# Two layers of feed-forward, gated convolution and matrix-memory recurrence

A Trainium2 kernel in raw Bass, and a series of changes to it. Each change is traced through the code, then its result is given.

The kernel runs two layers over 256 prompt tokens and 8 samples, with the residual kept in SBUF as eight tiles of 128 rows. SP streams weight chunks into four ring slots. The scalar engine writes a rounded hi half of each chunk and the vector engine the lo remainder. The PE multiplies the halves into one of two PSUM pairs, and the scalar or vector engine evacuates them. The pool engine loads the per-sample matrix states, which are scaled, updated and stored while later weight groups run. Semaphores with running counts order the engines' work: `split_hi`, `split_lo` and `chunk_done` for the ring, `pair_free` for PSUM, and separate counts for norms, tokens, heads and stores.

## The inputs

The reference program's inputs, by name, type and shape:

~~~text
x_prompt: float32 [1, 256, 1024]
x_sample: float32 [8, 1, 1024]
state_conv: float32 [2, 8, 2, 1024]
state_mlstm_c: float32 [2, 8, 4, 256, 512]
state_mlstm_n: float32 [2, 8, 4, 256]
state_mlstm_m: float32 [2, 8, 4]
g_ffn1: float32 [2, 1024]
w_ffn1_gu: float32 [2, 1024, 5632]
w_ffn1_down: float32 [2, 2816, 1024]
g_mix: float32 [2, 1024]
w_in: float32 [2, 1024, 11272]
w_conv: float32 [2, 3, 1024]
b_igate: float32 [2, 4]
b_fgate: float32 [2, 4]
g_head: float32 [2, 2048]
w_proj_a: float32 [2, 1024, 1024]
w_proj_b: float32 [2, 2048, 1024]
w_out: float32 [2, 1024, 1024]
g_ffn2: float32 [2, 1024]
w_ffn2_gu: float32 [2, 1024, 5632]
w_ffn2_down: float32 [2, 2816, 1024]
g_final: float32 [1024]
~~~

## The kernel

This version passes the check below. Parts that the changes do not touch are left out, as marked.

~~~python
import concourse.bass as bass
from concourse import mybir
from contextlib import ExitStack
F32 = mybir.dt.float32
F32R = mybir.dt.float32r
ACT = mybir.ActivationFunctionType
ALU = mybir.AluOpType
P = 128
DEPTH = 2
D = 1024
NP, NS = 256, 8
T = NP + NS
H, DK, DV = 4, 256, 512
D_FF = 2816
EPS = 1e-6
KT = D // P
FT = D_FF // P
VT_TILES = H * DV // P
VPH = DV // P
KPH = DK // P
GATE_COL = 3 * D + 2 * H * DK + 2 * H * DV
SLOTS = 4
CK = 4
GW = 2 * P
CHUNK = CK * GW
FFN_PAIRS = D_FF // GW
DOWN_CHUNKS = -(-FT // CK)
DOWN_GROUPS = D // GW
C_DOWN = FFN_PAIRS * 4
FFN_CHUNKS = C_DOWN + DOWN_CHUNKS * DOWN_GROUPS
FFN_GROUPS = 2 * FFN_PAIRS + DOWN_GROUPS
UNIT_GROUPS = D // GW
C_IN = FFN_CHUNKS
C_PA = C_IN + 11 * UNIT_GROUPS * 2
C_PB = C_PA + 4 * 2
C_WO = C_PB + 4 * 4
C_FFN2 = C_WO + 4 * 2
CHUNKS = C_FFN2 + FFN_CHUNKS
G_IN = FFN_GROUPS
G_PA = G_IN + 11 * UNIT_GROUPS
G_PB = G_PA + 4
G_WO = G_PB + 4
G_FFN2 = G_WO + 4
GROUPS = G_FFN2 + FFN_GROUPS
assert CHUNKS % SLOTS == 0 and C_IN % SLOTS == 0 and GROUPS % 2 == 0 and G_IN % 2 == 0
SCRATCH = 2048
AHEAD = 3
U_GB, U_GC, U_XA, U_Q, U_K, U_V, U_O = 0, 1, 2, 3, 4, 5, 7
ORDER_G = {name: G_IN + UNIT_GROUPS * n for n, name in enumerate(["q", "k", "v0", "v1", "gc", "xa", "gb", "o0", "o1", "ga", "gm"])}
PAR_FFN1, PAR_MIX, PAR_FFN2, PAR_CONV, PAR_HEAD, PARS = 0, 8, 16, 24, 48, 64
OP_NORM1, OP_NORM2, OP_YA, OP_MIX, OP_NORM3, OPS = 0, 8, 16, 24, 32, 40
SM_AW, SM_S, SM_N, SM_CV, SM_END = 0, 16, 112, 176, 304
NORMS = 3
def build_program(nc, x_prompt, x_sample, state_conv, state_c, state_n, state_m, g_ffn1, w_gu1, w_dn1,
                  g_mix, w_in, w_conv, b_i, b_f, g_head, w_pa, w_pb, w_out, g_ffn2, w_gu2, w_dn2, g_final,
                  y_prompt, y_sample, conv_p, c_p, n_p, m_p, conv_s, c_s, n_s, m_s):
    with ExitStack() as ctx:
        def sb(name, shape, dt=F32):
            return ctx.enter_context(nc.sbuf_tensor(name, shape, dt))
        def sem(name):
            return ctx.enter_context(nc.semaphore(name))
        X = sb("residual", [P, KT, T])
# ... lines 63 to 68 left out
        QK = sb("q_k", [P, 2 * KT, T])
        GA, GM = QK[:, 0:KT, :], QK[:, KT:2 * KT, :]
        VH = sb("v_heads", [P, VT_TILES, T])
        k_tok = sb("k_tokens", [P, 2, H * DK])
        v_tok = sb("v_tokens", [P, 2, H * DV])
        U = sb("conv_input", [P, KT, T])
        C = [sb(f"c_state{i}", [P, KPH, DV]) for i in range(2)]
# ... lines 76 to 80 left out
        val2 = sb("value_tmp2", [P, 2, T])
        sq = sb("squares", [P, 2, T])
        sq_sum = sb("square_sums", [P, 2, T])
        rstd = sb("rstd", [P, T])
        stage = sb("stage", [P, 2, DV])
        ident = sb("identity", [P, P])
        ones = sb("ones", [P, P])
        causal = sb("causal_limit", [P, NP])
        eps = sb("eps", [P, 1])
        pick = sb("pick_sample", [P, NS], F32R)
        par = sb("parameters", [P, DEPTH * PARS + KT])
        bias_i = sb("bias_i", [H, DEPTH])
        bias_f = sb("bias_f", [H, DEPTH])
        wg = sb("gate_weights", [P, KT, 2 * H])
        wg_h = sb("gate_weights_hi", [P, KT * 36 + P - 36], F32R)
        wg_l = sb("gate_weights_lo", [P, KT * 36 + P - 36], F32R)
        rows = sb("head_rows", [H, 2, NP])
        aw = sb("a_w_rows", [H, 2, NP])
        s_rows = sb("sample_rows", [H, 3, NS])
# ... lines 100 to 141 left out
        ps = ctx.enter_context(nc.psum_tensor("psum", [P, 8, 512], F32))
        pair = [ps[:, 0:2, 0:T], ps[:, 2:4, 0:T]]
        V_BANK, S_BANK, T_BANK = 4, 5, 6
# ... lines 145 to 147 left out
        den_p = ps[:, S_BANK, 256:512]
        np_ps = ps[:, S_BANK, 160:160 + H * KPH]
        npt_ps = ps[0:H * KPH, S_BANK, 256:256 + P]
        w_loaded = [sem(f"w_loaded{i}") for i in range(SLOTS)]
        split_hi = sem("split_hi")
        split_lo = sem("split_lo")
        chunk_done = sem("chunk_done")
        pair_free = [sem("pair0_free"), sem("pair1_free")]
        const_ready = sem("const_ready")
        passed = sem("passed")
        prep_loaded = sem("prep_loaded")
        prep_tr = sem("prep_transposed")
        prep_copied = sem("prep_copied")
        small_loaded = sem("small_loaded")
        sq_ready = sem("sq_ready")
        sums_ready = sem("sums_ready")
        norm_sum = sem("norm_sum")
        norm_root = sem("norm_root")
        operand_val = sem("operand_val")
# ... lines 167 to 217 left out
        y_copied = sem("y_copied")
        stored = sem("stored")
        m_stored = sem("m_stored")
        stage_stored = [sem("stage_stored0"), sem("stage_stored1")]
        n_stored = sem("n_stored")
        SMALL_LOADS = 5
        STAGE_STORES = H + 1
        PREP_LOADS = 3 + DEPTH * 5 + 3
        block = ctx.enter_context(nc.Block())
        def own_step(eng):
            eng.sem_inc(passed, 1)
        @block.sync
        def _(sp):
            def load(l, c, slot, dst, src):
                sp.wait_ge(split_lo, l * CHUNKS + c + 1)
                own_step(sp)
                sp.dma_start(dst, src).then_inc(w_loaded[slot], 16)
            def rows_of(w, l, k0, n, col):
                return w[bass.ds(l, 1), k0 * P:(k0 + n) * P, bass.ds(col, GW)].rearrange(
                    "a (k p) n -> p (a k) n", p=P)
            def to(slot, n=CK):
                return raw[slot][:, 0:n * GW].rearrange("p (k n) -> p k n", n=GW)
            def ffn(l, base, w_gu, w_dn):
                with sp.Fori(0, FFN_PAIRS) as i:
                    for j in range(4):
                        load(l, i * 4 + (base + j), j, to(j),
                             rows_of(w_gu, l, CK * (j % 2), CK, i * GW + (j // 2) * D_FF))
                with sp.Fori(0, DOWN_GROUPS // 2) as i:
                    for j in range(2 * DOWN_CHUNKS):
                        k0 = CK * (j % DOWN_CHUNKS)
                        n = min(CK, FT - k0)
                        load(l, i * (2 * DOWN_CHUNKS) + (base + C_DOWN + j), j % SLOTS, to(j % SLOTS, n),
                             rows_of(w_dn, l, k0, n, i * (2 * GW) + GW * (j // DOWN_CHUNKS)))
            def unit(l, c0, col):
                for j in range(8):
                    load(l, c0 + j, j % SLOTS, to(j % SLOTS), rows_of(w_in, l, CK * (j % 2), CK, col + GW * (j // 2)))
            with sp.Fori(0, DEPTH) as l:
                ffn(l, 0, w_gu1, w_dn1)
                with sp.Fori(0, 4) as i:
                    unit(l, i * 8 + C_IN, i * D + U_Q * D)
                unit(l, C_IN + 32, U_GC * D)
                unit(l, C_IN + 40, U_XA * D)
                unit(l, C_IN + 48, U_GB * D)
                with sp.Fori(0, 2) as i:
                    unit(l, i * 8 + (C_IN + 56), i * D + U_O * D)
                with sp.Fori(0, 2) as i:
                    unit(l, i * 8 + (C_IN + 72), i * D + (GATE_COL + 2 * H))
                with sp.Fori(0, 2) as i:
                    for j in range(4):
                        load(l, i * 4 + (C_PA + j), j, to(j), rows_of(w_pa, l, CK * (j % 2), CK, i * (2 * GW) + GW * (j // 2)))
                with sp.Fori(0, 4) as i:
                    for j in range(4):
                        load(l, i * 4 + (C_PB + j), j, to(j), rows_of(w_pb, l, CK * j, CK, i * GW))
                with sp.Fori(0, 2) as i:
                    for j in range(4):
                        load(l, i * 4 + (C_WO + j), j, to(j), rows_of(w_out, l, CK * (j % 2), CK, i * (2 * GW) + GW * (j // 2)))
                ffn(l, C_FFN2, w_gu2, w_dn2)
        @block.gpsimd
        def _(pool):
            pool.memset(ident[:, :], 0.0)
            pool.memset(causal[:, :], 0.0)
            pool.memset(eps[:, :], EPS)
            pool.drain()
            pool.affine_select(out=ident[:, :], in_=ident[:, :], compare_op=ALU.not_equal, fill=1.0, base=0,
                               pattern=[[-1, P]], channel_multiplier=1)
            pool.affine_select(out=causal[:, :], in_=causal[:, :], compare_op=ALU.is_ge, fill=-1e30, base=0,
                               pattern=[[1, NP]], channel_multiplier=-1)
            pool.memset(wg_h[:, :].bitcast(F32), 0.0)
            pool.memset(wg_l[:, :].bitcast(F32), 0.0).then_inc(const_ready, 1)
            with pool.Fori(0, DEPTH) as l:
                pool.wait_ge(chunk_done, l * CHUNKS + C_IN)
                own_step(pool)
                pool.memset(v_rows[:, :].bitcast(F32), 0.0).then_inc(v_zero, 1)
                def load_c(n, s, b, h):
                    pool.wait_ge(num_done, l * (NS * H) + (n + 1))
                    pool.wait_ge(c_stored[s], l * (16 * NS * H // 2) + (n - s) * 8)
                    pool.dma_start(C[s][:, :, :], state_c[bass.ds(l, 1), b, bass.ds(h, 1)].rearrange(
                        "x y (kt p) v -> p (x y kt) v", p=P)).then_inc(c_loaded[s], 16)
                with pool.Fori(0, H) as h:
                    for g in range(4):
                        for s in range(2):
                            load_c(h * 8 + (2 * g + s), s, g + 4 * s, h)
        def act_split(act, l, c, slot):
            act.wait_ge(w_loaded[slot], l * (16 * CHUNKS // SLOTS) + (c - slot) * 4 + 16)
            act.activation(hi[slot][:, :], raw[slot][:, :], ACT.Copy).then_inc(split_hi, 1)
        def dve_split(dve, l, c, slot):
            dve.wait_ge(split_hi, l * CHUNKS + c + 1)
            dve.tensor_tensor(lo[slot][:, :], raw[slot][:, :], hi[slot][:, :].bitcast(F32),
                              ALU.subtract).then_inc(split_lo, 1)
        def token_dst(t):
            n, dst = (t, k_tok) if t < 4 else (t - 4, v_tok)
            return dst[:, n % 2, (n // 2) * 512:(n // 2 + 1) * 512]
        @block.scalar
        def _(act):
            def ahead(l, c, j):
                act.wait_ge(chunk_done, l * CHUNKS + c)
                act_split(act, l, c + AHEAD, (j + AHEAD) % SLOTS)
            def wait_group(l, c_end):
                act.wait_ge(chunk_done, l * CHUNKS + c_end)
            for s in range(2):
                act.dma_start(x_rows[:, s, :], x_prompt[0, s * P:(s + 1) * P, :]).then_inc(prep_loaded, 16)
            act.dma_start(xs_rows, x_sample[:, 0, :]).then_inc(prep_loaded, 16)
            for i in range(DEPTH):
                for off, n, src in ((PAR_FFN1, 8, g_ffn1[i]), (PAR_MIX, 8, g_mix[i]), (PAR_FFN2, 8, g_ffn2[i]),
                                    (PAR_CONV, 24, w_conv[i].rearrange("j d -> (j d)")), (PAR_HEAD, 16, g_head[i])):
                    at = i * PARS + off
                    act.dma_start(par_rows[at:at + n, :], src.rearrange("(t p) -> t p", p=P)).then_inc(prep_loaded, 16)
            act.dma_start(gf_rows, g_final.rearrange("(t p) -> t p", p=P)).then_inc(prep_loaded, 16)
            act.dma_start(bias_i[:, :], b_i.rearrange("l h -> h l"), allow_slow_non_contiguous=True).then_inc(prep_loaded, 16)
            act.dma_start(bias_f[:, :], b_f.rearrange("l h -> h l"), allow_slow_non_contiguous=True).then_inc(prep_loaded, 16)
            norm_n = [0]
            def squares(l, q, g=None):
                n = norm_n[0]
                norm_n[0] += 1
                if g is None:
                    act.wait_ge(prep_copied, 4)
                else:
                    act.wait_ge(pair_free[g % 2], l * (GROUPS // 2) + (g // 2 + 1))
                if q >= 2:
                    act.wait_ge(sums_ready, l * (3 * NORMS) + (n // 4 * 3 + q - 1))
                dst = sq if q else sq_sum
                act.activation(dst[:, :, :], X[:, 2 * q:2 * q + 2, :], ACT.Square).then_inc(sq_ready, 1)
            def norm_root_of(l, n, scale=1.0 / D):
                act.wait_ge(norm_sum, l * NORMS + (n + 1))
                act.activation(rstd[:, :], ps[:, 7, 0:T], ACT.Sqrt, bias=eps[:, 0:1], scale=scale).then_inc(norm_root, 1)
            def norm_hi(l, n):
                for q in range(4):
                    act.wait_ge(operand_val, l * (4 * NORMS) + (4 * n + q + 1))
                    act.activation(A_h[:, 2 * q:2 * q + 2, :], (val, val2)[q % 2][:, :, :], ACT.Copy).then_inc(operand_hi, 1)
            def ffn(l, which, c0, g0):
                with act.Fori(0, FFN_PAIRS) as i:
                    for j in range(4):
                        ahead(l, i * 4 + (c0 + j), j)
                        if j == 1:
                            wait_group(l, i * 4 + (c0 + 2))
                            act.activation(act_tmp[:, :, :], pair[0], ACT.Silu).then_inc(pair_free[0], 1)
                    act.wait_ge(pair_free[1], l * (GROUPS // 2) + (i + (g0 // 2 + 1)))
                    act.activation(G_h[:, bass.ds(i * 2, 2), :], val[:, :, :], ACT.Copy).then_inc(hidden_hi, 1)
                for g in range(DOWN_GROUPS):
                    for j in range(DOWN_CHUNKS):
                        c = c0 + C_DOWN + g * DOWN_CHUNKS + j
                        if c + AHEAD < CHUNKS:
                            ahead(l, c, c)
                    squares(l, g, g0 + 2 * FFN_PAIRS + g)
            act.wait_ge(const_ready, 1)
            for q in range(4):
                squares(0, q)
            norm_n[0] = 0
            with act.Fori(0, DEPTH) as l:
                def l1(c=0):
                    return l + (1 + c)
                act.wait_ge(chunk_done, l * CHUNKS)
                act.dma_start(n_old[:, :], state_n[bass.ds(l, 1)].rearrange("a b h k -> (a b h) k")).then_inc(small_loaded, 16)
                act.dma_start(m_old[:, :], state_m[bass.ds(l, 1)].rearrange("a b h -> h (a b)"), allow_slow_non_contiguous=True).then_inc(small_loaded, 16)
                act.wait_ge(prep_tr, 4)
                act.dma_start(conv_rows, state_conv[bass.ds(l, 1)].rearrange("a b j d -> (a b j) d")).then_inc(small_loaded, 16)
# ... lines 374 to 395 left out
                act.activation(s_rows[:, :, :], s_rows[:, :, :], ACT.Exp).then_inc(gate_exps, 1)
                act.dma_start(m_p[bass.ds(l, 1), 0, :].rearrange("a h -> h a"), rows[:, 1, NP - 1:NP], allow_slow_non_contiguous=True).then_inc(m_stored, 16)
                act.dma_start(m_s[bass.ds(l, 1)].rearrange("a b h -> h (a b)"), m_new[:, :], allow_slow_non_contiguous=True).then_inc(m_stored, 16)
                def unit(c0, evac, sample=lambda g, s: None, last=lambda g: None):
                    for g in range(4):
                        for j in range(2):
                            sample(g, j)
                            ahead(l, c0 + 2 * g + j, 2 * g + j)
                        wait_group(l, c0 + 2 * g + 2)
                        evac(g)
                        last(g)
                with act.Fori(0, 2) as i:
                    unit(i * 8 + C_IN, lambda g: act.activation(
                        QK[:, bass.ds(i * 8 + 2 * g, 2), :], pair[g % 2], ACT.Copy).then_inc(pair_free[g % 2], 1))
                act.wait_ge(small_copied, l1())
                with act.Fori(0, 2) as i:
                    unit(i * 8 + (C_IN + 16), lambda g: act.activation(
                        VH[:, bass.ds(i * 8 + 2 * g, 2), :], pair[g % 2], ACT.Copy).then_inc(pair_free[g % 2], 1))
                def scale_c(n, s, b, h):
                    act.wait_ge(c_loaded[s], l * (16 * NS * H // 2) + (n - s) * 8 + 16)
                    act.activation(C[s][:, :, :], C[s][:, :, :], ACT.Copy,
                                   scale=s_bc[:, bass.ds(h, 1), 0, b:b + 1].rearrange("p a c -> p (a c)")).then_inc(c_scaled, 1)
                def store_c(n, s, b, h):
                    act.wait_ge(c_new, l * (NS * H) + (n + 1))
                    act.dma_start(c_s[bass.ds(l, 1), b, bass.ds(h, 1)].rearrange("x y (kt p) v -> p (x y kt) v", p=P),
                                  C[s][:, :, :]).then_inc(c_stored[s], 16)
                def samples(i, h0):
                    def step(g, s):
                        scale_c((i + h0) * 8 + (2 * g + s), s, g + 4 * s, i + h0)
                        if s:
                            store_c((i + h0) * 8 + 2 * g, 0, g, i + h0)
                    return step, lambda g: store_c((i + h0) * 8 + (2 * g + 1), 1, g + 4, i + h0)
                def token_copy(t):
                    if t % 2 == 0:
                        act.wait_ge(tr_done, l * 16 + (t + 1))
                        act.activation(token_dst(t), ps[:, T_BANK + t % 2, :], ACT.Copy).then_inc(tr_free[t % 2], 1)
                def v_row_hi(t):
                    act.wait_ge(v_zero, l1())
                    act.wait_ge(tr_done, l * 16 + (t + 1))
                    act.activation(v_rows[0:NS, (t - 12) * 512:(t - 11) * 512], ps[0:NS, T_BANK + t % 2, :],
                                   ACT.Copy).then_inc(v_hi, 1)
                def head_exps(h):
                    act.wait_ge(decay_arg, l * H + (h + 1))
                    act.activation(decay, decay, ACT.Exp)
                    act.activation(exp_m, ps[:, T_BANK + 1, 256:512], ACT.Exp, scale=-1.0).then_inc(decay_ready, 1)
                def head_square(h):
                    act.wait_ge(av_read, l * H + (h + 1))
                    if h == 0:
                        for s in range(2):
                            act.wait_ge(stage_stored[s], l * (16 * STAGE_STORES))
                    act.activation(stage[:, :, :].rearrange("p a (b t) -> p (a b) t", b=2),
                                   VH[:, VPH * h:VPH * h + VPH, 0:NP], ACT.Square).then_inc(head_sq, 1)
                def head_roots(h):
                    act.wait_ge(head_sum, l * H + (h + 1))
                    act.activation(head_r, den_p, ACT.Sqrt, bias=eps[:, 0:1], scale=1.0 / DV).then_inc(head_root, 1)
                def l1_last(i):
                    if i < 3:
# ... lines 453 to 464 left out
                def nothing(g):
                    pass
                unit(C_IN + 32, lambda g: act.activation(U[:, 2 * g:2 * g + 2, :], pair[g % 2], ACT.Copy)
                     .then_inc(pair_free[g % 2], 1), last=l1_last)
                unit(C_IN + 40, nothing, last=lambda g: l1_last(4 + g))
                unit(C_IN + 48, nothing, last=lambda g: l1_last(8 + g))
                act.wait_ge(n_out_ready, l1())
                for h in range(H):
                    act.dma_start(n_s[bass.ds(l, 1), :, h, :].rearrange("a b k -> (a b) k"),
                                  n_out[h * NS:(h + 1) * NS, :]).then_inc(n_stored, 16)
                for n in range(2 * H):
                    act.wait_ge(cp_copied, l * (2 * H) + (n + 1))
                    act.dma_start(c_p[bass.ds(l, 1), 0, n // 2, (n % 2) * P:(n % 2 + 1) * P, :].rearrange("a p v -> p (a v)"),
                                  stage[:, n % 2, :]).then_inc(stage_stored[n % 2], 16)
                act.wait_ge(npt_copied, l1())
                act.dma_start(n_p[bass.ds(l, 1), 0].rearrange("a h (kt p) -> (a h kt) p", p=P), np_row).then_inc(n_stored, 16)
                act.wait_ge(tail_copied, l1())
                act.dma_start(conv_p[bass.ds(l, 1), 0].rearrange("a r d -> (a r) d"),
                              stage[0:2, :, :].rearrange("p a b -> p (a b)")).then_inc(stage_stored[0], 16)
                act.dma_start(conv_s[bass.ds(l, 1), :, 1, :].rearrange("a b d -> (a b) d"),
                              stage[2:2 + NS, :, :].rearrange("p a b -> p (a b)")).then_inc(stage_stored[1], 16)
                def gate_evac(dst):
                    def evac(g):
                        act.activation(dst(g), pair[g % 2], ACT.Sigmoid).then_inc(pair_free[g % 2], 1)
                    return evac
                act.wait_ge(n_stored, l * (16 * (H + 1)) + 16 * (H + 1))
                with act.Fori(0, 2) as i:
                    def o_evac(g):
                        act.wait_ge(b_ready, l * 9 + (i * 4 + g))
                        act.activation(act_tmp[:, :, :], pair[g % 2], ACT.Sigmoid).then_inc(pair_free[g % 2], 1)
                    unit(i * 8 + (C_IN + 56), o_evac, *samples(i, 0))
                with act.Fori(0, 2) as i:
                    unit(i * 8 + (C_IN + 72), gate_evac(lambda g: QK[:, bass.ds(i * 8 + 2 * g, 2), :]), *samples(i, 2))
                with act.Fori(0, 2) as i:
                    for j in range(4):
                        ahead(l, i * 4 + (C_PA + j), j)
                act.wait_ge(hs_sum, l1())
                act.activation(r_den[:, :, :], den_s, ACT.Sqrt, bias=eps[:, 0:1], scale=1.0 / DV).then_inc(hs_root, 1)
                with act.Fori(0, 4) as i:
                    for j in range(4):
# ... lines 505 to 511 left out
                ffn(l, 1, C_FFN2, G_FFN2)
                norm_n[0] = 0
            norm_root_of(DEPTH, 0)
            for s in range(3):
                act.wait_ge(y_copied, 2 * (s + 1))
                dst, n = ((y_prompt[0, 0:P, :], P), (y_prompt[0, P:2 * P, :], P), (y_sample[:, 0, :], NS))[s]
                act.dma_start(dst, y_rows[0:n, s, :]).then_inc(stored, 16)
            act.wait_ge(stored, 16 * 3)
            act.wait_ge(small_loaded, DEPTH * 16 * SMALL_LOADS)
            act.wait_ge(m_stored, DEPTH * 16 * 2)
            for s in range(2):
                act.wait_ge(stage_stored[s], DEPTH * 16 * STAGE_STORES)
            act.wait_ge(n_stored, DEPTH * 16 * (H + 1))
            for s in range(2):
                act.wait_ge(c_stored[s], DEPTH * 16 * NS * H // 2)
        @block.vector
        def _(dve):
            TT, STT, TS = dve.tensor_tensor, dve.scalar_tensor_tensor, dve.tensor_scalar
            norm_n = [0]
            def ahead(l, c, j):
                dve_split(dve, l, c + AHEAD, (j + AHEAD) % SLOTS)
            def wait_group(l, c_end):
                dve.wait_ge(chunk_done, l * CHUNKS + c_end)
            def add_squares(l, q):
                n = norm_n[0]
                norm_n[0] += 1
                dve.wait_ge(sq_ready, l * (4 * NORMS) + (n + 1))
                if q:
                    if q > 1:
                        dve.wait_ge(sums_ready, l * (3 * NORMS) + (n // 4 * 3 + q - 1))
                    TT(sq_sum[:, :, :], sq_sum[:, :, :], sq[:, :, :], ALU.add).then_inc(sums_ready, 1)
            def norm_scale(l, n, off):
                dve.wait_ge(norm_root, l * NORMS + (n + 1))
                dve.reciprocal(rstd[:, :], rstd[:, :])
                dve.drain()
                def lo_of(q):
                    dve.wait_ge(operand_hi, l * (4 * NORMS) + (4 * n + q + 1))
                    TT(A_l[:, 2 * q:2 * q + 2, :], (val, val2)[q % 2][:, :, :], A_h[:, 2 * q:2 * q + 2, :].bitcast(F32),
                       ALU.subtract).then_inc(operand_ready, 2)
# ... lines 551 to 560 left out
            def par_at(l, c):
                return par[:, bass.ds(l * PARS + c, 1)]
            def ffn(l, which, c0, g0):
                with dve.Fori(0, FFN_PAIRS) as i:
                    for j in range(4):
                        ahead(l, i * 4 + (c0 + j), j)
                    wait_group(l, i * 4 + (c0 + 4))
                    dve.wait_ge(pair_free[0], l * (GROUPS // 2) + (i + (g0 // 2 + 1)))
                    TT(val[:, :, :], act_tmp[:, :, :], pair[1], ALU.mult).then_inc(pair_free[1], 1)
                    dve.wait_ge(hidden_hi, l * (2 * FFN_PAIRS) + (i + (which * FFN_PAIRS + 1)))
                    TT(G_l[:, bass.ds(i * 2, 2), :], val[:, :, :], G_h[:, bass.ds(i * 2, 2), :].bitcast(F32),
                       ALU.subtract).then_inc(hidden_ready, 1)
                for g in range(DOWN_GROUPS):
                    for j in range(DOWN_CHUNKS):
                        c = c0 + C_DOWN + g * DOWN_CHUNKS + j
                        if c + AHEAD < CHUNKS:
                            ahead(l, c, c)
                    wait_group(l, c0 + C_DOWN + (g + 1) * DOWN_CHUNKS)
                    STT(X[:, 2 * g:2 * g + 2, :], pair[g % 2], 0.5, X[:, 2 * g:2 * g + 2, :],
                        ALU.mult, ALU.add).then_inc(pair_free[g % 2], 1)
                    add_squares(l, g)
            dve.memset(ones[:, :], 1.0).then_inc(split_lo, SLOTS)
            dve.wait_ge(const_ready, 1)
            TT(pick[:, :], ident[:, 0:NS], ident[:, 32:32 + NS], ALU.add).then_inc(prep_copied, 1)
            dve.wait_ge(prep_tr, 1)
            dve.tensor_copy(par[:, :], ps[:, 4, 0:DEPTH * PARS + KT])
            for s in range(3):
                dve.wait_ge(prep_tr, s + 2)
                n = P if s < 2 else NS
                for half in range(2):
                    ins = dve.tensor_copy(X[:, 4 * half:4 * half + 4, s * P:s * P + n],
                                          ps[:, 2 * (s % 2) + half, 0:4 * n].rearrange("p (k t) -> p k t", k=4))
                ins.then_inc(prep_copied, 1)
            dve.drain()
            for q in range(4):
                add_squares(0, q)
            norm_n[0] = 0
            with dve.Fori(0, DEPTH) as l:
                def l1(c=0):
                    return l + (1 + c)
# ... lines 601 to 629 left out
                dve.drain()
                dve.wait_ge(m_stored, l * 32)
                TS(rows[:, 0, :], gate_mx, -1.0, None, ALU.mult)
                TT(rows[:, 1, :], gate_b, gate_mx, ALU.add)
# ... lines 634 to 638 left out
                def unit(c0, evac, sample=lambda g, s: None, last=lambda g: None):
                    for g in range(4):
                        for j in range(2):
                            sample(g, j)
                            ahead(l, c0 + 2 * g + j, 2 * g + j)
                        if evac:
                            wait_group(l, c0 + 2 * g + 2)
                            evac(g)
                        last(g)
# ... lines 648 to 668 left out
                def sample_state(n, s, b, h):
                    dve.wait_ge(c_scaled, l * (NS * H) + (n + 1))
                    dve.wait_ge(vbc_done, l * (NS * H) + (n + 1))
                    for kt in range(KPH):
                        w = wk_s[:, bass.ds(h, 1), kt, b:b + 1].rearrange("p a c -> p (a c)")
                        ins = STT(C[s][:, kt, :], ps[:, V_BANK, :], w, C[s][:, kt, :], ALU.mult, ALU.add)
                    ins.then_inc(c_new, 1)
                def samples(i, h0):
                    return lambda g, s: sample_state((i + h0) * 8 + (2 * g + s), s, g + 4 * s, i + h0)
                def token_copy(t):
                    if t % 2 == 1:
                        dve.wait_ge(tr_done, l * 16 + (t + 1))
                        dve.tensor_copy(token_dst(t), ps[:, T_BANK + t % 2, :]).then_inc(tr_free[t % 2], 1)
                def v_row_lo(t):
                    dve.wait_ge(v_hi, l * 4 + (t - 11))
                    cols = slice((t - 12) * 512, (t - 11) * 512)
                    TT(v_rows[32:32 + NS, cols], ps[0:NS, T_BANK + t % 2, :], v_rows[0:NS, cols].bitcast(F32),
                       ALU.subtract).then_inc(tr_free[t % 2], 1)
# ... lines 687 to 711 left out
                def head_norm(h):
                    dve.wait_ge(head_root, l * H + (h + 1))
                    dve.reciprocal(head_r, head_r)
                    dve.drain()
                    for v in range(VPH):
                        t = VH[:, VPH * h + v, 0:NP]
                        TT(t, t, head_r, ALU.mult)
# ... lines 719 to 742 left out
                def xa_evac(g):
                    TT(U[:, 2 * g:2 * g + 2, :], U[:, 2 * g:2 * g + 2, :], pair[g % 2], ALU.mult).then_inc(pair_free[g % 2], 1)
                    dve.drain()
                    dve.tensor_copy(u_keep[:, 2 * g:2 * g + 2, :], U[:, 2 * g:2 * g + 2, NP - 2:T])
# ... lines 747 to 778 left out
                    def o_evac(g):
                        tile = i * 8 + 2 * g
                        dve.wait_ge(pair_free[g % 2], l * (GROUPS // 2) + (i * 2 + (ORDER_G["o0"] // 2 + g // 2 + 1)))
                        for f in range(2):
                            w = par[:, bass.ds(l * PARS + (i * 8 + (PAR_HEAD + 2 * g + f)), 1)]
                            STT(val[:, f, 0:NP], act_tmp[:, f, 0:NP], w,
                                VH[:, bass.ds(tile + f, 1), 0:NP].rearrange("p a t -> p (a t)"), ALU.mult, ALU.mult)
                            TS(gate_s[:, bass.ds(tile + f, 1), :].rearrange("p a b -> p (a b)"), act_tmp[:, f, NP:T], w, None, ALU.mult)
                        dve.drain()
                        dve.tensor_copy(B_h[:, bass.ds(tile, 2), 0:NP], val[:, :, 0:NP])
                        dve.drain()
                        TT(B_l[:, bass.ds(tile, 2), 0:NP], val[:, :, 0:NP], B_h[:, bass.ds(tile, 2), 0:NP].bitcast(F32),
                           ALU.subtract).then_inc(b_ready, 1)
# ... lines 792 to 811 left out
                def pa_evac(g):
                    dst = GA[:, bass.ds(i * 4 + 2 * g, 2), :]
                    TT(dst, dst, pair[g % 2], ALU.mult).then_inc(pair_free[g % 2], 1)
# ... lines 815 to 832 left out
                def mix(g, idx):
                    TT(val[:, :, :], GM[:, idx, :], pair[g % 2], ALU.mult).then_inc(pair_free[g % 2], 1)
                    dve.drain()
                    TT(val[:, :, :], val[:, :, :], GA[:, idx, :], ALU.add)
                    dve.drain()
                    dve.tensor_copy(A_h[:, idx, :], val[:, :, :])
                    dve.drain()
                    TT(A_l[:, idx, :], val[:, :, :], A_h[:, idx, :].bitcast(F32), ALU.subtract).then_inc(operand_ready, 2)
# ... lines 841 to 866 left out
        def _(pe):
            def product(l, c, slot, n, out, src_h, src_l, k0, first, last, then=None):
# ... lines 869 to 871 left out
                for f in range(2):
                    cols = slice(f * P, (f + 1) * P)
                    for k in range(n):
# ... lines 875 to 877 left out
                        ins = pe.matmul(out[:, f, :], w_l[:, k, cols], src_h[:, k0 + k, :], start=False, stop=z)
                ins.then_inc(chunk_done, 1)
            def group_free(l, g2, p):
                pe.wait_ge(pair_free[p], l * (GROUPS // 2) + g2)
            def operand(l, n):
                pe.wait_ge(operand_ready, l * OPS + n)
            def norm_sums(l, n):
                pe.wait_ge(sums_ready, l * (3 * NORMS) + 3 * (n + 1))
                for f in range(2):
                    ins = pe.matmul(ps[:, 7, 0:T], ones[:, :], sq_sum[:, f, :], start=f == 0, stop=f == 1)
                ins.then_inc(norm_sum, 1)
            def ffn(l, which, c0, g0, op):
                with pe.Fori(0, FFN_PAIRS) as i:
                    for g in range(2):
# ... lines 892 to 906 left out
            pe.transpose(ps[:, 4, 0:P], par_rows, ident[:, :])
            pe.transpose(ps[:, 4, P:P + KT], gf_rows, ident[0:KT, 0:KT]).then_inc(prep_tr, 1)
            for s in range(3):
                n = P if s < 2 else NS
                if s == 2:
                    pe.wait_ge(prep_copied, 2)
                for k in range(KT):
                    src = x_rows[:, s, k * P:(k + 1) * P] if s < 2 else xs_rows[:, k * P:(k + 1) * P]
                    ins = pe.transpose(ps[:, 2 * (s % 2) + k // 4, (k % 4) * n:(k % 4 + 1) * n], src, ident[0:n, 0:n])
                ins.then_inc(prep_tr, 1)
            pe.wait_ge(prep_copied, 4)
            pe.transpose(ps[0:KT, 4, 0:KT], gf_rows[:, 0:KT], ident[0:KT, 0:KT]).then_inc(num_done, 2)
            with pe.Fori(0, DEPTH) as l:
                def l1(c=0):
                    return l + (1 + c)
# ... lines 922 to 932 left out
                ins.then_inc(gates_done, 1)
                def unit(c0, g0, before=lambda g, s: None, after=lambda g, s: None, end=lambda g: None):
                    for g in range(4):
                        for j in range(2):
                            before(g, j)
                            if j == 0:
                                group_free(l, g0 + g // 2, g % 2)
                            product(l, c0 + 2 * g + j, (2 * g + j) % SLOTS, CK, pair[g % 2], A_h, A_l, CK * j, j == 0, j == 1)
                            after(g, j)
                        end(g)
                with pe.Fori(0, 2) as i:
                    unit(i * 8 + C_IN, i * 2 + G_IN // 2)
                pe.wait_ge(gate_exps, l1())
                pe.wait_ge(small_loaded, l * (16 * SMALL_LOADS) + 16 * SMALL_LOADS)
                own_step(pe)
                for kind in range(2):
                    for st in range(2):
                        at = SM_AW + kind * 8 + st * 4
                        pe.transpose(ps[:, T_BANK, at:at + H], aw[:, kind, st * P:(st + 1) * P], ident[0:H, 0:H])
                for h in range(H):
                    at = SM_S + 24 * h
                    pe.matmul(ps[:, T_BANK, at:at + 24], ident[0:H, h:h + 1].broadcast_to([H, P]),
                              s_rows[:, :, :], start=True, stop=True)
                for kt in range(KPH):
# ... lines 957 to 964 left out
                def tokens(t):
                    if t < 2:
                        pe.wait_ge(small_copied, l1())
                    pe.wait_ge(tr_free[t % 2], l * 8 + t // 2)
                    for x in range(4):
                        if t < 4:
# ... lines 971 to 978 left out
                def scores(h):
                    if h == 0:
                        for p in range(2):
                            pe.wait_ge(tr_free[p], l * 8 + 8)
                    else:
                        pe.wait_ge(av_read, l * H + h)
# ... lines 985 to 993 left out
                def values(h):
                    pe.wait_ge(score_ready, l * H + (h + 1))
                    if h:
                        pe.wait_ge(head_root, l * H + h)
                    for v in range(VPH + 1):
                        out = den_p if v == VPH else ps[:, T_BANK + v // 2, (v % 2) * NP:(v % 2 + 1) * NP]
                        for st in range(2):
                            w = ones[:, :] if v == VPH else v_tok[:, st, h * DV + v * P:h * DV + (v + 1) * P]
                            ins = pe.matmul(out[:, st * P:NP], w, score[:, st * NP:st * NP + NP - st * P],
                                            start=st == 0, stop=st == 1)
                    ins.then_inc(av_done, 1)
                def head_sums(h):
                    pe.wait_ge(head_sum_ready, l * H + (h + 1))
                    pe.matmul(den_p, ones[:, :], decay[:, 0:NP], start=True, stop=True).then_inc(head_sum, 1)
                def broadcast_v(n, b, h):
                    pe.wait_ge(c_new, l * (NS * H) + n)
                    pe.matmul(ps[:, V_BANK, :], pick[:, b:b + 1].broadcast_to([P, P]),
                              v_rows[:, bass.ds(h * DV, DV)], start=True, stop=True).then_inc(vbc_done, 1)
                def numerator(n, s, b, h):
                    pe.wait_ge(c_new, l * (NS * H) + (n + 1))
                    for v in range(VPH):
                        for kt in range(KPH):
                            out = num_s[:, bass.ds(h, 1), v, b:b + 1].rearrange("p a c -> p (a c)")
                            q = q_s[:, bass.ds(h, 1), kt, b:b + 1].rearrange("p a c -> p (a c)")
                            ins = pe.matmul(out, C[s][:, kt, v * P:(v + 1) * P], q, start=kt == 0, stop=kt == KPH - 1)
                    ins.then_inc(num_done, 1)
                def sample_den():
                    pe.wait_ge(qn_ready, l1())
                    pe.matmul(den_s, ones[:, :], qn_sum[:, :, :], start=True, stop=True)
                    for kt in range(KPH):
                        ins = pe.transpose(n_rows_ps[:, kt * P:(kt + 1) * P], n_new[:, kt, :, :].rearrange("p h b -> p (h b)"), ident[:, :])
                    ins.then_inc(den_done, 1)
                def samples(i, h0):
                    return (lambda g, s: broadcast_v((i + h0) * 8 + (2 * g + s), g + 4 * s, i + h0),
                            lambda g, s: numerator((i + h0) * 8 + (2 * g + s), s, g + 4 * s, i + h0))
                def l1_end(i):
                    if i == 0:
                        for p in range(2):
                            pe.wait_ge(pair_free[p], l * (GROUPS // 2) + ORDER_G["gc"] // 2)
                    if i < 4:
                        for t in range(4 * i, 4 * i + 4):
# ... lines 1035 to 1060 left out
                pe.wait_ge(np_copied, l1())
                pe.transpose(npt_ps, np_col[:, :], ident[:, :]).then_inc(npt_done, 1)
                pe.wait_ge(cp_copied, l * (2 * H) + 2 * H)
                for k in range(KT):
# ... lines 1065 to 1070 left out
                with pe.Fori(0, 2) as i:
                    for g in range(2):
                        group_free(l, i + G_PA // 2, g)
                        for j in range(2):
                            operand(l, OP_YA + CK * (j + 1))
                            product(l, i * 4 + (C_PA + 2 * g + j), 2 * g + j, CK, pair[g], A_h, A_l, CK * j, j == 0, j == 1)
                pe.wait_ge(hs_sum_ready, l1())
                pe.matmul(den_s, ones[:, :], h_sum[:, :, :], start=True, stop=True).then_inc(hs_sum, 1)
                pe.wait_ge(b_ready, l * 9 + 9)
                own_step(pe)
                with pe.Fori(0, 2) as i:
                    for g in range(2):
                        group_free(l, i + G_PB // 2, g)
                        for j in range(4):
                            product(l, i * 8 + (C_PB + 4 * g + j), j, CK, pair[g], B_h, B_l, CK * j, j == 0, j == 3)
                with pe.Fori(0, 2) as i:
                    for g in range(2):
                        group_free(l, i + G_WO // 2, g)
                        for j in range(2):
# ... lines 1090 to 1095 left out
            for s in range(3):
                n = P if s < 2 else NS
                for half in range(2):
                    if s:
                        pe.wait_ge(y_copied, 2 * (s - 1) + half + 1)
                    else:
                        pe.wait_ge(norm_root, DEPTH * NORMS + 1)
                    for k in range(4):
                        ins = pe.transpose(ps[0:n, T_BANK + half, k * P:(k + 1) * P], U[:, 4 * half + k, s * P:s * P + n], ident[:, :])
                    ins.then_inc(y_tr, 1)
INPUTS = ["x_prompt", "x_sample", "state_conv", "state_mlstm_c", "state_mlstm_n", "state_mlstm_m",
          "g_ffn1", "w_ffn1_gu", "w_ffn1_down", "g_mix", "w_in", "w_conv", "b_igate", "b_fgate", "g_head",
          "w_proj_a", "w_proj_b", "w_out", "g_ffn2", "w_ffn2_gu", "w_ffn2_down", "g_final"]
OUTPUTS = [(1, NP, D), (NS, 1, D), (DEPTH, 1, 2, D), (DEPTH, 1, H, DK, DV), (DEPTH, 1, H, DK), (DEPTH, 1, H),
           (DEPTH, NS, 2, D), (DEPTH, NS, H, DK, DV), (DEPTH, NS, H, DK), (DEPTH, NS, H)]
def kernel(**inputs):
# ... lines 1112 to 1116 left out
    for name in INPUTS:
        a = np.ascontiguousarray(inputs[name])
        arrays[f"in_{name}"] = a
        args.append(nc.dram_tensor(f"in_{name}", a.shape, mybir.dt.from_np(a.dtype), kind="ExternalInput").ap())
    for i, shape in enumerate(OUTPUTS):
        args.append(nc.dram_tensor(f"out_{i}", shape, F32, kind="ExternalOutput").ap())
# ... lines 1123 to 1126 left out
~~~

## The check

Each version is built for the chip and then run in the instruction-level simulator with its race detector on. The run must end, and the outputs must be finite and agree with the reference within bounds. A version can fail by a data race (a PSUM bank conflict among them), a semaphore race, a deadlock, NaN or inf, wrong values, a read of memory that it has not written, or a refusal by the build. The simulator fills memory that was never written with NaN and refuses most reads of bytes that still belong to an earlier tile.

## Change 1, to the kernel above

~~~diff
--- before.py
+++ after.py
@@ -310,10 +310,10 @@
         @block.scalar
         def _(act):
             def ahead(l, c, j):
-                act.wait_ge(chunk_done, l * CHUNKS + c)
+                act.wait_ge(chunk_done, 1 + l * CHUNKS + c)
                 act_split(act, l, c + AHEAD, (j + AHEAD) % SLOTS)
             def wait_group(l, c_end):
-                act.wait_ge(chunk_done, l * CHUNKS + c_end)
+                act.wait_ge(chunk_done, 1 + l * CHUNKS + c_end)
             for s in range(2):
                 act.dma_start(x_rows[:, s, :], x_prompt[0, s * P:(s + 1) * P, :]).then_inc(prep_loaded, 16)
             act.dma_start(xs_rows, x_sample[:, 0, :]).then_inc(prep_loaded, 16)
@@ -332,7 +332,7 @@
                 if g is None:
                     act.wait_ge(prep_copied, 4)
                 else:
-                    act.wait_ge(pair_free[g % 2], l * (GROUPS // 2) + (g // 2 + 1))
+                    act.wait_ge(pair_free[g % 2], 1 + l * (GROUPS // 2) + (g // 2 + 1))
                 if q >= 2:
                     act.wait_ge(sums_ready, l * (3 * NORMS) + (n // 4 * 3 + q - 1))
                 dst = sq if q else sq_sum
@@ -351,7 +351,7 @@
                         if j == 1:
                             wait_group(l, i * 4 + (c0 + 2))
                             act.activation(act_tmp[:, :, :], pair[0], ACT.Silu).then_inc(pair_free[0], 1)
-                    act.wait_ge(pair_free[1], l * (GROUPS // 2) + (i + (g0 // 2 + 1)))
+                    act.wait_ge(pair_free[1], 1 + l * (GROUPS // 2) + (i + (g0 // 2 + 1)))
                     act.activation(G_h[:, bass.ds(i * 2, 2), :], val[:, :, :], ACT.Copy).then_inc(hidden_hi, 1)
                 for g in range(DOWN_GROUPS):
                     for j in range(DOWN_CHUNKS):
~~~

The scalar engine's waits on `chunk_done` in `ahead` and `wait_group`, and on `pair_free` in `squares` and `ffn`, each ask for a count higher by one. Two things are to be checked: whether `chunk_done` can reach each awaited count with the chunks already split, and whether `pair_free[1]` can reach the count awaited in `ffn` before `hidden_hi` is raised.

Each `product` ends in `ins.then_inc(chunk_done, 1)`. With `AHEAD = 3`, `ahead` for chunk c splits chunk c + 3 and now needs c + 1 products, the last of them on chunk c. Chunks up to c + 2 come before it in split order, so that count needs nothing behind the wait. At `j == 1` in the first pair, `wait_group` needs three products, the last on chunk 2, while hi halves already reach chunk 4. These counts are reachable.

In layer 0's first pair the vector engine multiplies `act_tmp` by `pair[1]` and raises `pair_free[1]` from 0 to 1. It then waits for `hidden_hi` to be 1. The scalar engine raises `hidden_hi` with its copy into `G_h`, which stands behind the `pair_free[1]` wait, now for 2. The second increment belongs to the vector engine's next trip, beyond its `hidden_hi` wait. Each engine waits for the other.

`squares` has a like circle: it asks `pair_free[0]` for 13 against 12 while `add_squares` awaits `sq_ready`. It follows all eleven trips, so the pair loop stops first.

Verdict: it deadlocks.

Result: the version deadlocked.

~~~text
DeadlockException: Deadlock detected!
simulate(): machine quiescent with 40 timeline(s) still parked — deadlock:
  core 0 I-10552: parked on SemWait { wait: SyncWait { sync_type: semaphore, id: 108, ant_name: Some("pair1_free"), wait_mode: sem_ge_reg, wait_value: None, wait_reg: Some("Activation_tmp_1630") }, receive_overhead_ns: 4 }
  core 0 I-10720: parked on SemWait { wait: SyncWait { sync_type: semaphore, id: 122, ant_name: Some("hidden_hi"), wait_mode: sem_ge_reg, wait_value: None, wait_reg: Some("DVE_tmp_3618") }, receive_overhead_ns: 11 }
  core 0 I-116: parked on SemWait { wait: SyncWait { sync_type: semaphore, id: 105, ant_name: Some("split_lo"), wait_mode: sem_ge_reg, wait_value: None, wait_reg: Some("SP_tmp_113") }, receive_overhead_ns: 0 }
[cut]
~~~

## Change 2, to the kernel above

~~~diff
--- before.py
+++ after.py
@@ -87,7 +87,7 @@
         ones = sb("ones", [P, P])
         causal = sb("causal_limit", [P, NP])
         eps = sb("eps", [P, 1])
-        pick = sb("pick_sample", [P, NS], F32R)
+        pick = sb("pick_sample", [40, NS], F32R)
         par = sb("parameters", [P, DEPTH * PARS + KT])
         bias_i = sb("bias_i", [H, DEPTH])
         bias_f = sb("bias_f", [H, DEPTH])
@@ -224,13 +224,10 @@
         STAGE_STORES = H + 1
         PREP_LOADS = 3 + DEPTH * 5 + 3
         block = ctx.enter_context(nc.Block())
-        def own_step(eng):
-            eng.sem_inc(passed, 1)
         @block.sync
         def _(sp):
             def load(l, c, slot, dst, src):
                 sp.wait_ge(split_lo, l * CHUNKS + c + 1)
-                own_step(sp)
                 sp.dma_start(dst, src).then_inc(w_loaded[slot], 16)
             def rows_of(w, l, k0, n, col):
                 return w[bass.ds(l, 1), k0 * P:(k0 + n) * P, bass.ds(col, GW)].rearrange(
@@ -286,8 +283,7 @@
             pool.memset(wg_l[:, :].bitcast(F32), 0.0).then_inc(const_ready, 1)
             with pool.Fori(0, DEPTH) as l:
                 pool.wait_ge(chunk_done, l * CHUNKS + C_IN)
-                own_step(pool)
-                pool.memset(v_rows[:, :].bitcast(F32), 0.0).then_inc(v_zero, 1)
+                pool.memset(v_rows[0:40, :].bitcast(F32), 0.0).then_inc(v_zero, 1)
                 def load_c(n, s, b, h):
                     pool.wait_ge(num_done, l * (NS * H) + (n + 1))
                     pool.wait_ge(c_stored[s], l * (16 * NS * H // 2) + (n - s) * 8)
@@ -581,7 +577,7 @@
                     add_squares(l, g)
             dve.memset(ones[:, :], 1.0).then_inc(split_lo, SLOTS)
             dve.wait_ge(const_ready, 1)
-            TT(pick[:, :], ident[:, 0:NS], ident[:, 32:32 + NS], ALU.add).then_inc(prep_copied, 1)
+            TT(pick[:, :], ident[0:40, 0:NS], ident[0:40, 32:32 + NS], ALU.add).then_inc(prep_copied, 1)
             dve.wait_ge(prep_tr, 1)
             dve.tensor_copy(par[:, :], ps[:, 4, 0:DEPTH * PARS + KT])
             for s in range(3):
@@ -944,7 +940,6 @@
                     unit(i * 8 + C_IN, i * 2 + G_IN // 2)
                 pe.wait_ge(gate_exps, l1())
                 pe.wait_ge(small_loaded, l * (16 * SMALL_LOADS) + 16 * SMALL_LOADS)
-                own_step(pe)
                 for kind in range(2):
                     for st in range(2):
                         at = SM_AW + kind * 8 + st * 4
@@ -1007,8 +1002,8 @@
                     pe.matmul(den_p, ones[:, :], decay[:, 0:NP], start=True, stop=True).then_inc(head_sum, 1)
                 def broadcast_v(n, b, h):
                     pe.wait_ge(c_new, l * (NS * H) + n)
-                    pe.matmul(ps[:, V_BANK, :], pick[:, b:b + 1].broadcast_to([P, P]),
-                              v_rows[:, bass.ds(h * DV, DV)], start=True, stop=True).then_inc(vbc_done, 1)
+                    pe.matmul(ps[:, V_BANK, :], pick[:, b:b + 1].broadcast_to([40, P]),
+                              v_rows[0:40, bass.ds(h * DV, DV)], start=True, stop=True).then_inc(vbc_done, 1)
                 def numerator(n, s, b, h):
                     pe.wait_ge(c_new, l * (NS * H) + (n + 1))
                     for v in range(VPH):
@@ -1077,7 +1072,6 @@
                 pe.wait_ge(hs_sum_ready, l1())
                 pe.matmul(den_s, ones[:, :], h_sum[:, :, :], start=True, stop=True).then_inc(hs_sum, 1)
                 pe.wait_ge(b_ready, l * 9 + 9)
-                own_step(pe)
                 with pe.Fori(0, 2) as i:
                     for g in range(2):
                         group_free(l, i + G_PB // 2, g)
~~~

The change cuts `pick` to 40 partitions, limits the `v_rows` memset and the `broadcast_v` matmul to 40 rows, and removes `own_step` with its shown calls. Two things are to be checked: whether `v_rows[0:40]` and `pick` hold every nonzero term of that product and no unwritten row, and whether each instruction that followed `own_step` stays ordered behind the preceding `wait_ge` calls.

`pick` is `ident[0:40, 0:NS]` plus `ident[0:40, 32:32 + NS]`, so column b holds ones at rows b and 32 + b and zeros elsewhere. With `NS` = 8 the highest such row is 39. `v_row_hi` writes rows 0 to 7 of `v_rows` after `v_zero`, and `v_row_lo` writes rows 32 to 39 after `v_hi`. Rows 8 to 31 keep the zeros of the memset over `v_rows[0:40, :]`. The matmul contracts exactly these 40 rows, all written on both operands, and each output partition is hi plus lo of sample b. Rows 40 to 127 had carried only zero weights.

`own_step` was `eng.sem_inc(passed, 1)`, an increment, which holds nothing back. In `load`, `sp.wait_ge(split_lo, ...)` still precedes `sp.dma_start`. The Trainium skill's page "DMA: Bandwidth & Descriptors" puts such a wait on the issuing sequencer before dispatch. The pool's `chunk_done` wait precedes the memset in its own stream. On the PE, `gate_exps` and `small_loaded` precede the transposes and `b_ready` precedes the `C_PB` loop. Each guarded instruction runs behind the same counts.

Verdict: it passes the check.

Result: the version passed the check.

## Change 3, to the kernel above

~~~diff
--- before.py
+++ after.py
@@ -487,10 +487,10 @@
                     def evac(g):
                         act.activation(dst(g), pair[g % 2], ACT.Sigmoid).then_inc(pair_free[g % 2], 1)
                     return evac
-                act.wait_ge(n_stored, l * (16 * (H + 1)) + 16 * (H + 1))
+                act.wait_ge(n_stored, 1 + l * (16 * (H + 1)) + 16 * (H + 1))
                 with act.Fori(0, 2) as i:
                     def o_evac(g):
-                        act.wait_ge(b_ready, l * 9 + (i * 4 + g))
+                        act.wait_ge(b_ready, 1 + l * 9 + (i * 4 + g))
                         act.activation(act_tmp[:, :, :], pair[g % 2], ACT.Sigmoid).then_inc(pair_free[g % 2], 1)
                     unit(i * 8 + (C_IN + 56), o_evac, *samples(i, 0))
                 with act.Fori(0, 2) as i:
@@ -518,12 +518,12 @@
                 act.dma_start(dst, y_rows[0:n, s, :]).then_inc(stored, 16)
             act.wait_ge(stored, 16 * 3)
             act.wait_ge(small_loaded, DEPTH * 16 * SMALL_LOADS)
-            act.wait_ge(m_stored, DEPTH * 16 * 2)
+            act.wait_ge(m_stored, 1 + DEPTH * 16 * 2)
             for s in range(2):
-                act.wait_ge(stage_stored[s], DEPTH * 16 * STAGE_STORES)
-            act.wait_ge(n_stored, DEPTH * 16 * (H + 1))
+                act.wait_ge(stage_stored[s], 1 + DEPTH * 16 * STAGE_STORES)
+            act.wait_ge(n_stored, 1 + DEPTH * 16 * (H + 1))
             for s in range(2):
-                act.wait_ge(c_stored[s], DEPTH * 16 * NS * H // 2)
+                act.wait_ge(c_stored[s], 1 + DEPTH * 16 * NS * H // 2)
         @block.vector
         def _(dve):
             TT, STT, TS = dve.tensor_tensor, dve.scalar_tensor_tensor, dve.tensor_scalar
@@ -531,7 +531,7 @@
             def ahead(l, c, j):
                 dve_split(dve, l, c + AHEAD, (j + AHEAD) % SLOTS)
             def wait_group(l, c_end):
-                dve.wait_ge(chunk_done, l * CHUNKS + c_end)
+                dve.wait_ge(chunk_done, 1 + l * CHUNKS + c_end)
             def add_squares(l, q):
                 n = norm_n[0]
                 norm_n[0] += 1
~~~

The scalar engine's waits on `n_stored` and `b_ready`, its closing waits on `m_stored`, `stage_stored`, `n_stored` and `c_stored`, and the vector engine's `wait_group` on `chunk_done` each ask for one more. Two things are to be checked: whether each semaphore the scalar engine awaits can reach its count there, and whether `chunk_done` can reach every count in the vector engine's `wait_group`, the last group's included.

`n_stored` gains 16 from each of four `n_s` stores and 16 from the `n_p` store, 80 per layer, all issued by the scalar engine before its wait. In layer 0 that wait now asks for 81, and later stores stand behind it. The scalar `o_evac` asks `b_ready` for 1 before the sigmoid whose `pair_free` increment lets the vector engine raise it. The closing `m_stored` wait asks for 65 of 64. None is reachable, but all stand after layer 0's first feed-forward.

There `C_DOWN` is 44 and each of four down groups takes `DOWN_CHUNKS` = 6 products. The pair loop's last trip asks for 45, the first down product, whose hidden tiles 0 to 3 come from the first two pairs. Groups 0 to 2 ask `chunk_done` for 51, 57 and 63, each one product into the following group, which uses the other PSUM pair. Group 3 asks for 69, but the feed-forward makes only 68. Product 68 is the first of `C_IN` and reads `A_h` and `A_l`, the normalised residual. That norm's `norm_sums` needs `sums_ready` at 6. The first norm gave 3 and groups 1 and 2 gave 2, making 5. The sixth is `add_squares(l, 3)`, behind the vector engine's own wait and its `STT`. PE and vector engine wait on each other.

Verdict: it deadlocks.

Result: the version deadlocked.

~~~text
DeadlockException: Deadlock detected!
simulate(): machine quiescent with 14 timeline(s) still parked — deadlock:
  Core 0: PE waits for DVE, DVE waits for PE.
  The program has branches, so an instruction said to be still to come may never run.
  Core 0: PE is stuck at I-6399 (Matmult, kernel.py:887): sums_ready (Sem116) is 5 and must be >= 6. DVE I-3682 (TensorTensor, kernel.py:542) adds 1 on each pass of its loop, and DVE is stuck in that loop at I-3743; 8 more instructions would add to it.
  Core 0: DVE is stuck at I-3743 (TensorScalarPtr, kernel.py:579): chunk_done (Sem106) is 68 and must be >= 69. PE I-5931 (Matmult, kernel.py:878) adds 1 on each pass of its loop, and PE is stuck in that loop at I-6399; 103 more instructions would add to it.
[cut]
~~~
